# A change to a kernel

A Trainium2 kernel in raw Bass. Each change is traced through the code before it is run; then its result is given, and at the end why.

## The inputs

From the reference program:

~~~python
D_MODEL = 1024
BATCH = 1
SEQ = 512
DEPTH = 2
HEAD_DIM = 64
GRID_W = 64
NA_HEADS = 4
NA_WIN_ROWS = 8
NA_WIN_COLS = 16
DIL_HEADS = 6
DIL_PATTERNS = ((128, 1), (512, 4), (2048, 16))
DIL_Q_BLOCK = 128
CONV_CH = 384
CONV_WIDTH = 31
ROPE_THETA = 10000.0
NORM_EPS = 1e-6
NEG_INF = -1e30
NA_W = NA_HEADS * HEAD_DIM
DIL_W = DIL_HEADS * HEAD_DIM
D_MIX = NA_W + DIL_W + CONV_CH
D_IN = 4 * NA_W + 4 * DIL_W + 3 * CONV_CH
kernel_name = "hybrid_na_dilated_conformer_block"
_drawn_inputs = setup_inputs
def setup_inputs(seed: int = 0) -> dict:
    key = jax.random.key(seed)
    ks = jax.random.split(key, 13)
    f32 = jnp.float32
    x = jax.random.normal(ks[0], (BATCH, SEQ, D_MODEL), f32)
    norm_g = 1.0 + 0.01 * jax.random.normal(ks[1], (DEPTH, D_MODEL), f32)
    w_in = jax.random.normal(ks[2], (DEPTH, D_MODEL, D_IN), f32) * D_MODEL ** -0.5
    na_rpb = 0.02 * jax.random.normal(ks[3], (DEPTH, NA_HEADS, 2 * NA_WIN_ROWS - 1, 2 * NA_WIN_COLS - 1), f32)
    conv_w = jax.random.normal(ks[4], (DEPTH, CONV_WIDTH, CONV_CH), f32) * CONV_WIDTH ** -0.5
    conv_b = 0.01 * jax.random.normal(ks[5], (DEPTH, CONV_CH), f32)
    conv_ln_g = 1.0 + 0.01 * jax.random.normal(ks[6], (DEPTH, CONV_CH), f32)
    conv_ln_b = 0.01 * jax.random.normal(ks[7], (DEPTH, CONV_CH), f32)
    pw_w = jax.random.normal(ks[8], (DEPTH, CONV_CH, CONV_CH), f32) * CONV_CH ** -0.5
    pw_b = 0.01 * jax.random.normal(ks[9], (DEPTH, CONV_CH), f32)
    w_out = jax.random.normal(ks[10], (DEPTH, D_MIX, D_MODEL), f32) * D_MIX ** -0.5
    final_g = 1.0 + 0.01 * jax.random.normal(ks[11], (D_MODEL,), f32)
    return {"x": x, "norm_g": norm_g, "w_in": w_in, "na_rpb": na_rpb, "conv_w": conv_w,
            "conv_b": conv_b, "conv_ln_g": conv_ln_g, "conv_ln_b": conv_ln_b, "pw_w": pw_w,
            "pw_b": pw_b, "w_out": w_out, "final_g": final_g}
def setup_inputs(seed=0):
    import zlib
    import numpy as np
    out = dict(_drawn_inputs(seed))
    spreads = {}
    factors = {'norm_g': 8.0,
     'na_rpb': 8.0,
     'conv_b': 8.0,
     'conv_ln_g': 8.0,
     'conv_ln_b': 8.0,
     'pw_b': 8.0,
     'final_g': 5.652}
    for name, (base, spread) in spreads.items():
        noise = np.random.default_rng([zlib.crc32(name.encode()), seed]).standard_normal(out[name].shape)
        drawn = base * np.exp(spread * noise) if base else spread * noise
        out[name] = __import__('jax').numpy.asarray(drawn.astype(out[name].dtype))
    for name, factor in factors.items():
        out[name] = (out[name] * factor).astype(out[name].dtype)
    return out
~~~

## The kernel

This version passes the check below. Parts that the changes do not touch are left out, as marked.

~~~python
from contextlib import ExitStack
import numpy as np
import concourse.bass as bass
from concourse import mybir
F32 = mybir.dt.float32
F32R = mybir.dt.float32r
ALU = mybir.AluOpType
ACT = mybir.ActivationFunctionType
P = 128
SEQ = 512
D = 1024
DEPTH = 2
GRID_W = 64
ROWS = SEQ // GRID_W
HD = 64
NA_HEADS, DIL_HEADS = 4, 6
WIN_COLS = 16
PATTERNS = ((128, 1), (512, 4), (2048, 16))
CLASSES = PATTERNS[1][1]
REACH = PATTERNS[0][0] // 2
CONV_CH = 384
TAPS = 31
HALO = TAPS // 2
EPS = 1e-6
NEG = -1e30
KD = D // P
# ... lines 27 to 40 stand in the diff
RAW = 4
AHEAD = SPL - 2
# ... lines 43 to 48 stand in the diff
DPAIRS = DIL_HEADS // 2
UPP = 8
UNITS = PAIRS * UPP
# ... lines 52 to 60 left out
NKEY = ROWS * NAW
BLK = 32
NA_STEP = P // 2
NA_BLOCKS = (SEQ - P) // NA_STEP + 1
# ... lines 65 to 71 stand in the diff
P_G, P_W, P_B = 0, 8, 8 + CT * TAPS
P_LG, P_LB, P_PB = P_B + CT, P_B + 2 * CT, P_B + 3 * CT
TOGETHER = 2
PARTS = [(0, 0, 2), (1, 0, 2), (0, 2, 5), (1, 2, 5), (0, 5, KD), (1, 5, KD), (2, 0, KD // 2), (2, KD // 2, KD)]
FIRST = 3
ON_SCALAR = 1
PARTS_AT = {0: [0], 1: [1], 2: [2, 3], 5: [4, 5], KD: [6, 7]}
X_GROUPS = [(0, 1), (1, 2), (2, 3), (3, 5), (5, 6), (6, 8)]
X_ORDER = [list(range(KD))] + [[2, 3, 4, 0, 5, 6, 1, 7]] * (DEPTH - 1)
# ... lines 81 to 97 left out
def build(nc, xT, w_in, w_pw, w_out, prm, gfin, nabias, lncnt, rope, out):
    with ExitStack() as ctx:
        def sb(name, shape, dt=F32):
            return ctx.enter_context(nc.sbuf_tensor(name, shape, dt))
        def bank(name):
            return ctx.enter_context(nc.psum_tensor(name, [P, SEQ], F32))
        def sem(name):
            return ctx.enter_context(nc.semaphore(name))
        x = sb("x", [P, KD, SEQ])
        act_hi = sb("act_hi", [P, KD, SEQ], F32R)
        act_lo = sb("act_lo", [P, KD, SEQ], F32R)
        y = sb("y", [P, KD, SEQ])
        w_hi = sb("w_hi", [P, SPL, KD, P], F32R)
# ... lines 111 to 121 stand in the diff
        acc2 = ub[:, CT * (SEQ + 2 * HALO):]
        s_hi = sb("s_hi", [P, CT, SEQ], F32R)
        s_lo = sb("s_lo", [P, CT, SEQ], F32R)
# ... lines 125 to 127 left out
        raw = pT[:, :, :, :].rearrange("p r a (b t) -> p (r a b) t", t=P).rearrange("p (r k) t -> p r k t", r=RAW)
        bias = sb("bias", [P, 2, NKEY])
        sq = sb("sq", [P, 2, SEQ])
        zs, zsw = sq[:, 0, :], sq[:, 1, :]
        ssq = sb("ssq", [P, SEQ])
        rstd = sb("rstd", [P, SEQ])
# ... lines 134 to 145 left out
        rcol = sb("rcol", [P, QT])
        ssum = sb("ssum", [P, 2 * QT])
        part = sb("part", [P, QT])
# ... lines 149 to 153 left out
        ob = misc
        raw_in = [sem(f"raw_in{i}") for i in range(RAW)]
        whi_in = [sem(f"whi_in{i}") for i in range(SPL)]
        wlo_in = [sem(f"wlo_in{i}") for i in range(SPL)]
# ... lines 158 to 167 left out
        hi_ready = sem("hi_ready")
        lo_ready = sem("lo_ready")
        part_in = [sem(f"part_in{i}") for i in range(len(PARTS))]
        part_hi = sem("part_hi")
# ... lines 172 to 176 left out
        tile_done = sem("tile_done")
        act_used = sem("act_used")
        acc_free = sem("acc_free")
# ... lines 180 to 188 left out
        qk_ready = sem("qk_ready")
# ... lines 190 to 199 left out
        pv_done = sem("pv_done")
        pair_final = sem("pair_final")
        th_ready = sem("th_ready")
        th_used = sem("th_used")
        hn_ready = sem("hn_ready")
# ... lines 205 to 210 stand in the diff
        x_blocks = sem("x_blocks")
        x_moved = sem("x_moved")
        gf_in = sem("gf_in")
        rows_done = sem("rows_done")
# ... lines 215 to 237 left out
        def landed(l, c):
            return 16 * sum(not by_engines(d % N_CH) for d in range(c % SPL, N_CH * l + c + 1, SPL))
# ... lines 240 to 248 left out
        def rows_of(c):
            return CT if N_IN <= c < N_IN + CT else KD
# ... lines 251 to 259 left out
        Y_OF_GATE = {"ag": 0, "bg": 2, "cg": 5}
        def emptied(l, c):
# ... lines 262 to 267 stand in the diff
            return IN_TILES.index(("bv", g) if g < DPAIRS else ("av", g - DPAIRS))
        def rope_of(c):
            kind, j = IN_TILES[c]
# ... lines 271 to 280 left out
        LAST_PAIR = ROW_PARTS[2]
        LAST = DEPTH - 1
# ... lines 283 to 297 stand in the diff
        P_MOVED, P_MOVED_TOO = ([16 * QUADS * n for n in BY_SP], [16 * QUADS * (QUADS - n) for n in BY_SP])
        PV_LOCAL = 39
# ... lines 300 to 318 stand in the diff
            if n < DUNITS:
                return prob[:, n % PROBS, 0:DKEY]
# ... lines 321 to 325 left out
        def x_turned(half):
            first, end = X_TILES[half]
# ... lines 328 to 336 left out
        block = ctx.enter_context(nc.Block())
        @block.sync
        def _(sp):
# ... lines 340 to 352 left out
            def load_part(i):
                c, part = part_of(i)
                sp.dma_start(raw[:, c, part, :], w_in[0, c][:, part, :]).then_inc(part_in[i], 16)
            def swap(l, r):
                sp.wait_ge(acc_free, emptied(l, IN_TILES.index(("bk" if r % 2 else "bq", r // 2))))
                for h in range(4):
# ... lines 359 to 389 stand in the diff
                for j in range(BY_SP[q]):
                    sp.dma_start(p_there(q)[BLK * j:BLK * (j + 1), NKEY * i:NKEY * (i + 1)],
                                 p_turned(q)[BLK * i:BLK * (i + 1), NKEY * j:NKEY * (j + 1)]).then_inc(p_moved[q], 16)
            def move_x(half, i):
                n = KD // 2 * QT * BLK
                sp.wait_ge(x_blocks, KD // 2 * (half + 1))
# ... lines 396 to 416 left out
            for l in range(DEPTH):
# ... lines 418 to 420 left out
                    load_next(l, c)
                for n in range(UNITS):
# ... lines 423 to 436 stand in the diff
                        move_p(l, *P_MOVES[n])
                for n in range(UNITS, max(P_MOVES) + 1):
                    move_p(l, *P_MOVES[n])
                if l == LAST:
                    sp.wait_ge(tile_done, N_CH * LAST + OUT0 + KD // 2)
                    sp.wait_ge(m_ready, UNITS * DEPTH)
# ... lines 443 to 451 left out
            for a in range(QT):
                sp.wait_ge(res_act, a + 1)
                sp.wait_ge(res_dve, a + 1)
                sp.dma_start(out[a, :, :], res[:, 2 * a:2 * a + 2, :]).then_inc(out_in, 16)
            sp.wait_ge(out_in, 16 * QT)
# ... lines 457 to 463 stand in the diff
                    if ready is not None:
                        pe.wait_ge(ready[0], ready[1] + i + 1)
                    nc.tensor.matmul(to[:, :], w_hi[:, slot, k, :], a_hi[:, k, :], start=i == 0, stop=False)
                    nc.tensor.matmul(to[:, :], w_lo[:, slot, k, :], a_hi[:, k, :], start=False, stop=False)
                    last = nc.tensor.matmul(to[:, :], w_hi[:, slot, k, :], a_lo[:, k, :], start=False, stop=i == K - 1)
# ... lines 469 to 472 left out
            def open_tile(l, c):
# ... lines 474 to 477 left out
                else:
                    pe.wait_ge(wlo_in[(N_CH * l + c) % SPL], landed(l, c))
                if c in (2, 3):
                    if l:
# ... lines 482 to 488 stand in the diff
                    pe.wait_ge(part_lo, part_with(c, first))
                products(c, act_hi, act_lo, first, end, order=X_ORDER[l], ready=ready)
            def first_products(i):
                for c in range(TOGETHER):
# ... lines 493 to 503 stand in the diff
                if kps[0] == 0 and half == 0:
                    pe.wait_ge(m_ready, UNITS * DEPTH)
                elif kps[0] == 0:
                    pe.wait_ge(pt_ready, DUNITS * DEPTH)
                    pe.wait_ge(pair_final, PAIRS * DEPTH)
                    pe.wait_ge(acc_free, emptied(LAST, N_IN + 2))
                ks = [2 * kp + kk for kp in kps for kk in range(2)]
                for i, a in ([(i, a) for a in range(QT) for i in ks] if ks[-1] == KD - 1 else
                             [(i, a) for i in ks for a in range(QT)]):
# ... lines 513 to 521 stand in the diff
                    last = nc.tensor.matmul(to[:, :], act_lo[:, k, rows], w_hi[:, slot, w, :], start=False,
                                            stop=i == KD - 1)
                    if half and i == KD - 1:
                        last.then_inc(rows_done, 1)
                if not half or ks[-1] < KD - 1:
                    last.then_inc(tile_done, 1)
# ... lines 528 to 531 left out
            def norm_col(l, k, adds):
                take_misc(l, k)
                pe.wait_ge(add_done, adds)
                for a in range(QT):
                    last = nc.tensor.matmul(misc[:, a * P:a * P + 1], ssq[:, a * P:(a + 1) * P], ones[:, 0:1],
                                            start=True, stop=True)
                last.then_inc(misc_ready, 1)
            def norm_bc(l, k, roots):
                take_misc(l, k)
                pe.wait_ge(pow_ready, roots)
                for a in range(QT):
                    last = nc.tensor.transpose(misc[:, a * P:(a + 1) * P], rcol[:, a:a + 1].to_broadcast([P, P]),
                                               ident[:, :])
                last.then_inc(misc_ready, 1)
            def scores(l, n):
                g, _, b = unit(n)
                if n % UPP == 0:
                    if g < DPAIRS:
                        pe.wait_ge(qk_ready, ROPES * l + 2 * (g + 1))
                    else:
                        pe.wait_ge(acc_free, emptied(l, IN_TILES.index(("ak", g - DPAIRS))))
                if n:
# ... lines 554 to 573 stand in the diff
                        for r in range(QUADS):
                            for h in range(2):
                                last = product(b, r, h, 0, NKEY,
                                               lambda t: t[:, ROWS * NA_LO[b]:ROWS * NA_LO[b] + NKEY])
                                if r == QUADS - 1:
                                    last.then_inc(s_ready, 1)
            def turn(l, n):
# ... lines 581 to 584 left out
                for i in range(DKEY // P):
                    last = nc.tensor.transpose(tp[:, i * P:(i + 1) * P],
# ... lines 587 to 593 stand in the diff
                else:
# ... lines 595 to 600 stand in the diff
                    pe.wait_ge(pair_final, PAIRS * l + g)
                if g < DPAIRS:
                    def of_class(t, r):
# ... lines 604 to 616 stand in the diff
                    for b in range(QT):
                        there = p_there(UPP // BATCH * (g - DPAIRS) + b // 2).rearrange("p (i u h t) -> p u h i t", i=QUADS,
                                                                                    u=BATCH, t=BLK)
                        for half in range(2):
                            for i in range(QUADS):
                                last = nc.tensor.matmul(ob[BLK * i:BLK * (i + 1), b * P:(b + 1) * P],
# ... lines 623 to 633 left out
            for l in range(DEPTH):
# ... lines 635 to 684 left out
                for c in range(N_IN + CT + 2, N_CH):
                    open_tile(l, c)
                    products(c, act_hi, act_lo, order=X_ORDER[l + 1], used=act_used if c == N_CH - 1 else None)
        @block.scalar
        def _(act):
# ... lines 690 to 703 stand in the diff
                    (split_hi if by_engines(f[1]) else negate)(*f)
            def x_there(l, k):
                if l == 0:
                    act.wait_ge(x_in[next(i for i, (first, end) in enumerate(X_GROUPS) if first <= k < end)], 16)
                else:
                    act.wait_ge(acc_free, x_tile(l, k))
# ... lines 710 to 732 left out
            def tanh(l, key, src):
                i = TH_SEQ.index(key)
                act.wait_ge(th_used, TH_L * l + i)
                nc.scalar.activation(th[:, :], src, ACT.Tanh).then_inc(th_ready, 1)
            def exps(l, n):
# ... lines 738 to 743 stand in the diff
            def empty_turn(l, n):
                g, h, b = unit(n)
                act.wait_ge(t_ready, DUNITS * l + n + 1)
                if n % UPP == 0 and g:
                    act.wait_ge(pv_done, PAIRS * l + g)
# ... lines 749 to 768 left out
            def load_first(to, src, done):
                act.dma_start(to, src).then_inc(done, 16)
            c, part = part_of(ON_SCALAR)
            load_first(par[:, :], prm[0], par_in)
            load_first(raw[:, c, part, :], w_in[0, c][:, part, :], part_in[ON_SCALAR])
            act.wait_ge(consts, 2)
            nc.scalar.activation(th[:, 0:1], ones[:, 0:1], ACT.Copy).then_inc(tables, 1)
# ... lines 776 to 782 stand in the diff
                        first_hi(pt)
                    if i == 0:
# ... lines 785 to 795 left out
                for c in range(PRE):
                    split_next(l, c)
                    kind, j = IN_TILES[c]
                    if kind == "cb":
                        mid = u[:, j, HALO:HALO + SEQ]
                        act.wait_ge(acc_free, emptied(l, c))
                        nc.scalar.activation(mid, mid, ACT.Tanh).then_inc(cbt_ready, 1)
                for n in range(SLOTS):
                    if LAG < n <= DUNITS + LAG:
                        empty_turn(l, n - LAG - 1)
                    if n < UNITS:
# ... lines 807 to 812 stand in the diff
                    elif n < SLOTS - 1:
                        split_next(l, N_IN + n - UNITS)
# ... lines 815 to 852 left out
        @block.gpsimd
        def _(pool):
# ... lines 855 to 866 stand in the diff
                    load_hi(*f)
            def lo_next(l, c):
# ... lines 869 to 943 left out
        def _(dve):
# ... lines 945 to 960 left out
            def scaled_by_column(dst, c, factor):
                def view(a):
                    return a.rearrange("p (r c) -> p c r", c=GRID_W)
# ... lines 964 to 972 stand in the diff
                if kind == "cb":
                    scaled(u[:, j, HALO:HALO + SEQ], c, 0.5).then_inc(acc_free, 1)
                elif kind == "ca":
                    half = y[:, KD - CT + j, :]
                    scaled(half, c, 0.5).then_inc(acc_free, 1)
                    dve.wait_ge(acc_free, emptied(l, c))
                    dve.wait_ge(cbt_ready, CT * l + j + 1)
                    mid = u[:, j, HALO:HALO + SEQ]
                    nc.vector.scalar_tensor_tensor(out=mid, in0=mid, scalar=1.0, in1=half, op0=ALU.add,
                                                   op1=ALU.mult).then_inc(u_ready, 1)
                elif kind in ("bq", "bk"):
                    scaled(zs, c, HD ** -0.5 if kind == "bq" else 1.0).then_inc(acc_free, 1)
                    dve.wait_ge(acc_free, emptied(l, c))
                    is_k = kind == "bk"
                    if j or l:
# ... lines 988 to 1004 stand in the diff
                    ins = nc.vector.tensor_tensor(queries[:, (DPAIRS + j) % 2, :].rearrange("p (b r c) -> p r b c", b=QT, r=ROWS),
                                                  by_block(bank_of(c)[:, :]), by_block(rstd[:, :]), ALU.mult)
                    ins.then_inc(acc_free, 1)
                elif kind == "ak":
                    scaled_by_column(keys[:, (DPAIRS + j) % 2, :], c, HD ** -0.5).then_inc(acc_free, 1)
                else:
                    scaled(y[:, Y_OF_GATE[kind] + j, :], c, 0.5).then_inc(acc_free, 1)
            def rotated(l, r):
# ... lines 1013 to 1027 stand in the diff
                else:
                    dve.wait_ge(x_moved, X_MOVED)
                to = ub[:, 0:KD // 2 * SEQ].rearrange("p (j k a t) -> p k a j t", j=QUADS, k=KD // 2, t=BLK)
# ... lines 1031 to 1033 left out
            def conv_taps(l, first, count):
                for i in range(first, min(first + count, STEPS)):
                    j, t = divmod(i, TAPS + 1)
                    dst = (y[:, KD - CT + j, :], acc2[:, :])[t % 2]
# ... lines 1038 to 1041 left out
                    src = u[:, j, t % TAPS:t % TAPS + SEQ]
# ... lines 1043 to 1054 left out
            def maxima(l, n):
# ... lines 1056 to 1061 left out
                if g < DPAIRS:
                    w, add = DKEY, cnt[:, DKEY * b:DKEY * (b + 1)]
                else:
                    w, m = NKEY, BIASES * l + n - DUNITS
                    dve.wait_ge(bias_in[m % BIAS_RING], 16 * (m // BIAS_RING + 1))
                    add = bias_of(m)
# ... lines 1068 to 1070 left out
            def turn_p(l, n):
                dve.wait_ge(p_ready, UNITS * l + n + 1)
                q, u = divmod(n - DUNITS, BATCH)
# ... lines 1074 to 1080 stand in the diff
                dve.wait_ge(e_ready, UNITS * l + n + 1)
                nc.vector.reciprocal(rden[:, n % 4:n % 4 + 1], den[:, n % 4:n % 4 + 1]).then_inc(r_ready, 1)
            def silu(l, key, t):
                dve.wait_ge(th_ready, TH_L * l + TH_SEQ.index(key) + 1)
                nc.vector.scalar_tensor_tensor(out=t, in0=th[:, :], scalar=1.0, in1=t, op0=ALU.add,
                                               op1=ALU.mult).then_inc(th_used, 1)
            def gated(l, g):
# ... lines 1088 to 1091 left out
                if g < DPAIRS:
                    t = t.rearrange("p (b a r) -> p b a r", b=QT, r=CLASSES)
                    o = ob[:, :].rearrange("p (b r a) -> p b a r", b=QT, r=CLASSES)
                    ins = nc.vector.tensor_tensor(t, o, t, ALU.mult)
# ... lines 1096 to 1116 left out
            def add_squares(l, i):
                dve.wait_ge(sq_ready, SQ_L * l + i + 1)
                if i >= 2:
                    dve.wait_ge(add_done, ADD_L * l + i - 1)
                nc.vector.tensor_tensor(ssq[:, :], sq[:, 0, :] if i == 1 else ssq[:, :], sq[:, i % 2, :],
# ... lines 1122 to 1129 stand in the diff
            def weights_next(l, c):
                f = follows(l, c + AHEAD)
                if f is not None and by_engines(f[1]) and (f[0] or f[1] >= EARLY):
# ... lines 1133 to 1295 left out
def dil_table():
    r, a = np.meshgrid(np.arange(CLASSES), np.arange(PCLS), indexing="ij")
    r, a = r.ravel(), a.ravel()
# ... lines 1299 to 1305 stand in the diff
        count = np.zeros(diff.shape, np.int64)
        for w, d in PATTERNS:
            count += (np.abs(diff) <= (w // 2) // d * d) & (diff % d == 0)
# ... lines 1309 to 1312 left out
    half = HD // 2
# ... lines 1314 to 1324 left out
    first = np.clip(col - WIN_COLS // 2, 0, GRID_W - WIN_COLS)
# ... lines 1326 to 1359 left out
~~~

## The check

Each version is built for the chip and then run in the instruction-level simulator with its race detector on. The run must end, and the outputs must be finite and agree with the reference within bounds. A version can fail by a data race, a semaphore race, a deadlock, NaN or inf, wrong values, a read of memory that it has not written, or a refusal by the build. The simulator fills memory that was never written with NaN and refuses most reads of bytes that still belong to an earlier tile.

## Change 1, to the kernel above

~~~diff
--- before.py
+++ after.py
@@ -27,14 +27,15 @@
 CT = CONV_CH // P
 QT = SEQ // P
 IN_TILES = [("cb", 0), ("bq", 0), ("ca", 0), ("bk", 0), ("cb", 1), ("ca", 1), ("bq", 1), ("cb", 2), ("bk", 1),
-            ("ca", 2), ("bv", 0), ("bq", 2), ("bg", 0),
-            ("bk", 2), ("bv", 1), ("bg", 1), ("bv", 2),
+            ("bv", 0), ("bv", 1), ("bq", 2), ("bg", 0),
+            ("bk", 2), ("ca", 2), ("bg", 1), ("bv", 2),
             ("aq", 0), ("ak", 0), ("av", 0), ("bg", 2),
             ("aq", 1), ("ak", 1), ("av", 1), ("ag", 0),
             ("ag", 1), ("cg", 0), ("cg", 1), ("cg", 2)]
 PART_AT = {"aq": 0, "ak": 256, "av": 512, "ag": 768, "bq": 1024, "bk": 1408, "bv": 1792, "bg": 2176,
            "ca": 2560, "cb": 2944, "cg": 3328}
 N_IN = len(IN_TILES)
+V_GROUPS = [(0, 1), (2,)]
 PRE = 9
 N_CH = N_IN + CT + KD
 SPL = 5
@@ -43,6 +44,8 @@
 CAST_AHEAD = SPL - 1
 RAW_AHEAD = AHEAD + RAW
 assert N_CH % SPL == 0
+def slot_of(c):
+    return (c + 1) % SPL
 def by_engines(c):
     return c < PRE
 PAIRS = 5
@@ -65,7 +68,10 @@
 PCLS = P // CLASSES
 NEAR = 2 * P
 DKEY = NEAR + P
-NEAR_LO = [min(max(P * b - REACH, 0), SEQ - NEAR) // CLASSES for b in range(QT)]
+NEAR_BLOCKS = [(0, 1), (1, QT), (2, QT + 1), (2, 3)]
+NEAR_RUNS = [[(0, 0, NEAR)], [(0, P, P + REACH), (P + REACH, REACH, REACH)],
+             [(0, 2 * P, P + REACH), (P + REACH, P + REACH, REACH)], [(0, 2 * P, NEAR)]]
+V_FAR = QT + 2
 assert BLK == PCLS and all(d == 1 or d % CLASSES == 0 for _, d in PATTERNS)
 BIASES, BIAS_RING, BIAS_AT = UNITS - DUNITS, 6, 14
 PREP = 8 + CT * TAPS + 4 * CT
@@ -111,11 +117,10 @@
         w_lo = sb("w_lo", [P, SPL, KD, P], F32R)
         queries = sb("q", [P, 2, SEQ])
         keys = sb("k", [P, 2, SEQ])
-        v = sb("v", [P, 2, 4, NA_BLOCKS * BLK])
-        v_far = sb("v_far", [P, 2, 4, CLASSES * BLK])
+        v = sb("v", [P, 2, V_FAR + CLASSES, P])
         vs = sb("vs", [P, 2, SEQ])
         vT, vB = vs[:, 0, :], vs[:, 1, :]
-        v_way = nc.dram_tensor("v_way", (DEPTH, PAIRS, BLK, P // BLK, SEQ), F32, kind="Internal").ap()
+        v_way = nc.dram_tensor("v_way", (DEPTH, PAIRS, P * SEQ), F32, kind="Internal").ap()
         zc = sb("zc", [P, 2, SEQ])
         ub = sb("ub", [P, CT * (SEQ + 2 * HALO) + SEQ])
         u = ub[:, 0:CT * (SEQ + 2 * HALO)].rearrange("p (j t) -> p j t", j=CT)
@@ -205,6 +210,7 @@
         shi_ready = sem("shi_ready")
         slo_ready = sem("slo_ready")
         dve_own = sem("dve_own")
+        v_mixed = sem("v_mixed")
         v_blocks = sem("v_blocks")
         v_stored = sem("v_stored")
         v_moved = [sem(f"v_moved{i}") for i in range(2)]
@@ -262,6 +268,20 @@
             return ACC0 + N_CH * l + c + 1
         def x_tile(l, k):
             return emptied(l - 1, N_IN + CT + k)
+        def group_of(c):
+            if c >= N_IN or IN_TILES[c][0] != "bv":
+                return None
+            return next(gs for gs in V_GROUPS if IN_TILES[c][1] in gs)
+        def first_tile(gs):
+            return IN_TILES.index(("bv", gs[0]))
+        def last_use(c):
+            gs = group_of(c) if c >= 0 else None
+            return c if gs is None else first_tile(gs) + len(gs) - 1
+        def chunks_in(c):
+            gs = group_of(c)
+            n = QT // len(gs)
+            first = n * (c - first_tile(gs))
+            return range(first, first + n)
         def bank_of(c):
             return sc[c % 2] if c in (2, 3) else acc[c % 2]
         def v_tile(g):
@@ -283,15 +303,16 @@
         OUT0 = N_IN + CT
         ROOTS = 2 * DEPTH
         QUADS = P // BLK
-        NEAR_EVEN, NEAR_ODD = slice(0, QT * BLK), slice(QT * BLK, NA_BLOCKS * BLK)
-        V_STORED = 16 * QUADS
         def v_moves(g):
-            return 4 * QUADS if g < DPAIRS else QUADS
+            return 1 if g < DPAIRS else QUADS
+        def rows_there(l, g):
+            return emptied(l, IN_TILES.index(("bv", next(gs for gs in V_GROUPS if g in gs)[-1])))
         def v_landed(l, g):
             pairs = [(m, p) for m in range(l + 1) for p in range(PAIRS) if p % 2 == g % 2 and (m, p) <= (l, g)]
             return sum(16 * v_moves(p) for _, p in pairs)
-        V_STORES = {4: 0, 12: 1, 16: 2, 23: 3, 31: 4}
-        V_LOADS = {5: 0, 13: 1, 17: 2, 24: 3, 36: 4}
+        V_STORES = {4: (0, 1), 16: (2,), 23: (3,), 31: (4,)}
+        V_LOADS = {4: 0, 8: 1, 18: 2, 24: 3, 36: 4}
+        V_MIXES = {6: 0, 8: 1, 18: 2}
         X_TILES = [(0, KD // 2), (KD // 2, KD)]
         BY_SP = [QUADS // 2] * (LOCAL // BATCH - 1) + [QUADS - 1]
         P_MOVES = {30 + 4 * q + i: (q, i) for q in range(LOCAL // BATCH) for i in range(QUADS)}
@@ -300,19 +321,11 @@
         X_BLOCKS = {26: 0}
         X_MOVES = {27 + i: (0, i) for i in range(QUADS)}
         X_MOVED = 16 * QUADS * QUADS
-        def v_buf(g):
-            return zs if g == 1 else vB
-        def v_blocked(g):
-            if g < DPAIRS:
-                return v_buf(g).rearrange("p (m j t) -> p m j t", j=QUADS, t=BLK)
-            return v_buf(g).rearrange("p (z m t) -> p m z t", z=2, t=BLK)
-        def by_class(t):
-            return t.rearrange("p (r a) -> p r a", r=CLASSES)
         def in_order(t):
             return t.rearrange("p (a r) -> p r a", r=CLASSES)
-        def near_block(b, half):
-            first, odd = divmod(NEAR_LO[b] + PCLS * half, PCLS)
-            return first + (QT if odd else 0)
+        def blocks(g):
+            return v[:, g % 2].rearrange("p m f -> p (m f)")[:, 0:QUADS * NA_BLOCKS * BLK].rearrange("p (i c) -> p i c",
+                                                                                                   i=QUADS)
         def na_block(b, half):
             return ROWS * NA_LO[b] // NA_STEP + 2 * half
         def p_of(n):
@@ -359,31 +372,25 @@
                     o = 32 * (h ^ 1)
                     sp.dma_start(zsw[32 * h:32 * h + 32, :], zs[o:o + 32, :]).then_inc(swap_in, 16)
             def store_v(l, g):
-                sp.wait_ge(v_blocks, PAIRS * l + g + 1)
-                for i in range(QUADS):
-                    sp.dma_start(v_way[l, g, :, i, :], v_buf(g)[BLK * i:BLK * (i + 1), :]).then_inc(v_stored, 16)
+                if g < DPAIRS:
+                    sp.wait_ge(acc_free, rows_there(l, g))
+                    to = v_way[l, g].rearrange("(c p f) -> p c f", c=QT, p=P)
+                    sp.dma_start(to, v[:, g % 2, 0:QT, :]).then_inc(v_stored, 16)
+                else:
+                    sp.wait_ge(v_blocks, (PAIRS - DPAIRS) * l + g - DPAIRS + 1)
+                    sp.dma_start(v_way[l, g].rearrange("(p t) -> p t", p=P), vB).then_inc(v_stored, 16)
             def load_v(l, g):
-                sp.wait_ge(v_stored, V_STORED * (PAIRS * l + g + 1))
-                if PAIRS * l + g >= 2:
-                    sp.wait_ge(pv_done, PAIRS * l + max(g - 1, 0))
+                sp.wait_ge(v_stored, 16 * (PAIRS * l + g + 1))
+                if g < DPAIRS:
+                    t = v_way[l, g].rearrange("(a r f) -> a r f", r=CLASSES, f=P)
+                    sp.dma_start(v[:, g % 2, V_FAR:, :], t).then_inc(v_moved[g % 2], 16)
+                    return
+                sp.wait_ge(pv_done, PAIRS * l + g - 1)
                 for j in range(QUADS):
-                    to = v[BLK * j:BLK * (j + 1), g % 2]
-                    if g < DPAIRS:
-                        half = BLK // 2
-                        low = NEAR_ODD.stop - NEAR_ODD.start
-                        t = v_way[l, g].rearrange("p i (j c) -> j p i c", j=QUADS)
-                        sp.dma_start(to[:, :, NEAR_EVEN], t[j]).then_inc(v_moved[g % 2], 16)
-                        sp.dma_start(to[0:half, :, NEAR_ODD], t[j][half:BLK, :, 0:low]).then_inc(v_moved[g % 2], 16)
-                        sp.dma_start(to[half:BLK, :, NEAR_ODD], t[j][0:half, :, BLK:BLK + low])\
-                            .then_inc(v_moved[g % 2], 16)
-                        t = v_way[l, g].rearrange("p i (r j c) -> j p (i r) c", r=CLASSES, j=QUADS)[j]
-                        sp.dma_start(v_far[BLK * j:BLK * (j + 1), g % 2].rearrange("p i (r c) -> p (i r) c", r=CLASSES), t)\
-                            .then_inc(v_moved[g % 2], 16)
-                    else:
-                        first = BLK * (j // 2)
-                        t = v_way[l, g].rearrange("p i (z c) -> z p i c", z=2)[j % 2]
-                        t = t[:, :, first:first + BLK * NA_BLOCKS]
-                        sp.dma_start(to[:, :, 0:BLK * NA_BLOCKS], t).then_inc(v_moved[g % 2], 16)
+                    first = BLK * (j // 2)
+                    t = v_way[l, g].rearrange("(i p z c) -> z p i c", i=QUADS, p=BLK, z=2)[j % 2]
+                    t = t[:, :, first:first + BLK * NA_BLOCKS]
+                    sp.dma_start(blocks(g)[BLK * j:BLK * (j + 1)], t).then_inc(v_moved[g % 2], 16)
             def move_p(l, q, i):
                 sp.wait_ge(p_blocks, LOCAL * l + BATCH * (q + 1))
                 sp.wait_ge(pv_done, PAIRS * l + DPAIRS)
@@ -423,14 +430,14 @@
                     c, ends = tile_at(n)
                     if ends and (r := rope_of(c)) is not None:
                         swap(l, r)
+                    for g in V_STORES.get(n, ()):
+                        store_v(l, g)
+                    if n in V_LOADS:
+                        load_v(l, V_LOADS[n])
                     if BIAS_AT <= n < BIAS_AT + BIAS_RING:
                         load_bias(l, n - BIAS_AT)
                     if DUNITS + 2 <= n < DUNITS + 2 + BIASES - BIAS_RING:
                         load_bias(l, n - DUNITS - 2 + BIAS_RING)
-                    if n in V_STORES:
-                        store_v(l, V_STORES[n])
-                    if n in V_LOADS:
-                        load_v(l, V_LOADS[n])
                     if l == LAST and n in X_MOVES:
                         move_x(*X_MOVES[n])
                     if n in P_MOVES:
@@ -457,7 +464,7 @@
         @block.tensor
         def _(pe):
             def products(c, a_hi, a_lo, first=0, end=None, order=None, ready=None, used=None):
-                slot, to, K = c % SPL, bank_of(c), rows_of(c)
+                slot, to, K = slot_of(c), bank_of(c), rows_of(c)
                 end = K if end is None else end
                 for i in range(first, end):
                     k = i if order is None else order[i]
@@ -482,7 +489,36 @@
                         pe.wait_ge(m_ready, UNITS * l)
                 else:
                     pe.wait_ge(acc_free, emptied(l, c - (4 if c in (4, 5) else 2)))
+            def v_products(l, c, half):
+                gs, base, chunks = group_of(c), slot_of(first_tile(group_of(c))), chunks_in(c)
+                width = P * len(gs)
+                mine = chunks[half * len(chunks) // 2:(half + 1) * len(chunks) // 2]
+                def weights(w, k):
+                    return w[:, base:base + len(gs), k, :]
+                for m in mine:
+                    at = width * (m - chunks[0])
+                    to, rows = bank_of(c)[:, at:at + width], slice(m * P, (m + 1) * P)
+                    for i, k in enumerate(X_ORDER[l]):
+                        nc.tensor.matmul(to, act_hi[:, k, rows], weights(w_hi, k), start=m == chunks[0] and i == 0,
+                                         stop=False)
+                        nc.tensor.matmul(to, act_lo[:, k, rows], weights(w_hi, k), start=False, stop=False)
+                    if m == 0:
+                        for t in range(len(gs)):
+                            pe.wait_ge(wlo_in[(first_tile(gs) + t) % SPL], landed(l, first_tile(gs) + t))
+                    for i, k in enumerate(X_ORDER[l]):
+                        last = nc.tensor.matmul(to, act_hi[:, k, rows], weights(w_lo, k), start=False,
+                                                stop=m == chunks[-1] and i == KD - 1)
+                if half:
+                    last.then_inc(tile_done, 1)
             def in_tile(l, c, first=0, end=KD, ready=None):
+                if (gs := group_of(c)) is not None:
+                    if c == first_tile(gs) and first == 0:
+                        for t in range(len(gs)):
+                            pe.wait_ge(whi_in[(c + t) % SPL], landed(l, c + t))
+                    if first == 0:
+                        pe.wait_ge(acc_free, emptied(l, c - 2))
+                    v_products(l, c, first // (KD // 2))
+                    return
                 if first == 0:
                     open_tile(l, c)
                 elif l == 0 and c < FIRST:
@@ -493,11 +529,11 @@
                     to, part = bank_of(c), part_with(c, i)
                     pe.wait_ge(part_hi, part)
                     pe.wait_ge(xhi_ready, i + 1)
-                    nc.tensor.matmul(to[:, :], w_hi[:, c, i, :], act_hi[:, i, :], start=i == 0, stop=False)
+                    nc.tensor.matmul(to[:, :], w_hi[:, slot_of(c), i, :], act_hi[:, i, :], start=i == 0, stop=False)
                     pe.wait_ge(part_lo, part)
-                    nc.tensor.matmul(to[:, :], w_lo[:, c, i, :], act_hi[:, i, :], start=False, stop=False)
+                    nc.tensor.matmul(to[:, :], w_lo[:, slot_of(c), i, :], act_hi[:, i, :], start=False, stop=False)
                     pe.wait_ge(xlo_ready, i + 1)
-                    last = nc.tensor.matmul(to[:, :], w_hi[:, c, i, :], act_lo[:, i, :], start=False, stop=i == KD - 1)
+                    last = nc.tensor.matmul(to[:, :], w_hi[:, slot_of(c), i, :], act_lo[:, i, :], start=False, stop=i == KD - 1)
                     if i == KD - 1:
                         last.then_inc(tile_done, 1)
             def row_products(half, kps):
@@ -513,9 +549,9 @@
                     if half == 0:
                         pe.wait_ge(ylo_ready, KD * LAST + i + 1)
                     c, w = OUT0 + KD // 2 * half + i // 2, slice(QT * (i % 2), QT * (i % 2 + 1))
-                    slot = c % SPL
+                    slot = slot_of(c)
                     if a == 0 and i % 2 == 0:
-                        pe.wait_ge(wlo_in[slot], landed(LAST, c))
+                        pe.wait_ge(wlo_in[c % SPL], landed(LAST, c))
                     to, rows, k = ROW_BANKS[half][a], slice(a * P, (a + 1) * P), K_ORDER[i]
                     nc.tensor.matmul(to[:, :], act_hi[:, k, rows], w_hi[:, slot, w, :], start=i == 0, stop=False)
                     nc.tensor.matmul(to[:, :], act_hi[:, k, rows], w_lo[:, slot, w, :], start=False, stop=False)
@@ -554,20 +590,19 @@
                     pe.wait_ge(m_ready, UNITS * l + n)
                 def product(b, r, h, first, end, keys_of):
                     own, rows = slice(HD * h, HD * (h + 1)), slice(BLK * r, BLK * (r + 1))
+                    q = queries[own, g % 2, b * P:(b + 1) * P]
                     return nc.tensor.matmul(sc[2 * (b % 2) + h][rows, first:end],
-                                            queries[own, g % 2, b * P + BLK * r:b * P + BLK * (r + 1)],
+                                            in_order(q)[:, r] if g < DPAIRS else q[:, rows],
                                             keys_of(keys[own, g % 2, :]), start=True, stop=True)
                 for b in range(b, b + 2):
                     if g < DPAIRS:
-                        def near(t):
-                            t = t.rearrange("p (r a) -> p r a", r=CLASSES)[:, :, NEAR_LO[b]:NEAR_LO[b] + 2 * PCLS]
-                            return t.rearrange("p r (u a) -> p u r a", u=2)
+                        for at, first, width in NEAR_RUNS[b]:
+                            for r in range(CLASSES):
+                                for h in range(2):
+                                    product(b, r, h, at, at + width, lambda t: t[:, first:first + width])
                         for r in range(CLASSES):
                             for h in range(2):
-                                product(b, r, h, 0, NEAR, near)
-                        for r in range(CLASSES):
-                            for h in range(2):
-                                last = product(b, r, h, NEAR, DKEY, lambda t: t[:, P * r:P * (r + 1)])
+                                last = product(b, r, h, NEAR, DKEY, lambda t: in_order(t)[:, r])
                                 if r == CLASSES - 1:
                                     last.then_inc(s_ready, 1)
                     else:
@@ -587,7 +622,9 @@
                                                prob[:, n % PROBS, i * P:(i + 1) * P], ident[:, :])
                 last.then_inc(t_ready, 1)
             def v_of(g, i, block):
-                return v[:, g % 2, i, BLK * block:BLK * (block + 1)]
+                if g < DPAIRS:
+                    return v[:, g % 2, block, BLK * i:BLK * (i + 1)]
+                return blocks(g)[:, i, BLK * block:BLK * (block + 1)]
             def values(l, g):
                 if g < DPAIRS:
                     pe.wait_ge(pt_ready, DUNITS * l + UPP * (g + 1))
@@ -595,6 +632,8 @@
                     for q in range(UPP // BATCH * (g - DPAIRS), UPP // BATCH * (g - DPAIRS + 1)):
                         pe.wait_ge(p_moved[q], P_MOVED[q] * (l + 1))
                         pe.wait_ge(p_moved_too[q], P_MOVED_TOO[q] * (l + 1))
+                if g < DPAIRS:
+                    pe.wait_ge(v_mixed, DPAIRS * l + g + 1)
                 pe.wait_ge(v_moved[g % 2], v_landed(l, g))
                 pe.wait_ge(misc_free, MISC_L * l + USES_BEFORE[g])
                 if g >= 1:
@@ -604,13 +643,13 @@
                         return t.rearrange("p (b r a) -> p r b a", b=QT, r=CLASSES)[:, r]
                     for r in range(CLASSES):
                         for i in range(QUADS):
-                            nc.tensor.matmul(of_class(ob[BLK * i:BLK * (i + 1), :], r), v_far[:, g % 2, i, BLK * r:BLK * (r + 1)],
+                            nc.tensor.matmul(of_class(ob[BLK * i:BLK * (i + 1), :], r), v_of(g, i, V_FAR + r),
                                              of_class(pT[:, BLK * i // HD, 2, :], r), start=r == 0, stop=False)
                     for b in range(QT):
                         for half in range(2):
                             for i in range(QUADS):
                                 last = nc.tensor.matmul(ob[BLK * i:BLK * (i + 1), b * P:(b + 1) * P],
-                                                        v_of(g, i, near_block(b, half)),
+                                                        v_of(g, i, NEAR_BLOCKS[b][half]),
                                                         pT[:, BLK * i // HD, half, b * P:(b + 1) * P], start=False,
                                                         stop=(b, half) == (QT - 1, 1))
                 else:
@@ -690,14 +729,14 @@
             def negate(l, c):
                 K = rows_of(c)
                 act.wait_ge(whi_in[c % SPL], landed(l, c))
-                nc.scalar.activation(w_lo[:, c % SPL, 0:K, :], w_hi[:, c % SPL, 0:K, :].bitcast(F32), ACT.Copy,
+                nc.scalar.activation(w_lo[:, slot_of(c), 0:K, :], w_hi[:, slot_of(c), 0:K, :].bitcast(F32), ACT.Copy,
                                      scale=-1.0).then_inc(neg_ready, 1)
             def split_hi(l, c):
                 m = nth(l, c) - 1
                 if N_CH * l + c >= SPL:
                     act.wait_ge(tile_done, N_CH * l + c - SPL + 1)
                 act.wait_ge(raw_in[m % RAW], 16 * (m // RAW + (m % RAW >= FIRST)))
-                nc.scalar.activation(w_hi[:, c % SPL, :, :], raw[:, m % RAW, :, :], ACT.Copy).then_inc(hi_ready, 1)
+                nc.scalar.activation(w_hi[:, slot_of(c), :, :], raw[:, m % RAW, :, :], ACT.Copy).then_inc(hi_ready, 1)
             def split_next(l, c):
                 f = follows(l, c + AHEAD)
                 if f is not None and (f[0] or f[1] >= EARLY):
@@ -738,6 +777,11 @@
                 act.wait_ge(m_ready, UNITS * l + n + 1)
                 nc.scalar.activation(p_of(n), p_of(n), ACT.Exp, scale=-1.0, bias=nmx[:, n % 4:n % 4 + 1],
                                      accum_out=den[:, n % 4:n % 4 + 1]).then_inc(e_ready, 1)
+            def mix(l, g):
+                act.wait_ge(acc_free, rows_there(l, g))
+                for rows, first in ((slice(P // 2, P), 0), (slice(0, P // 2), 2)):
+                    ins = nc.scalar.activation(v[rows, g % 2, QT:V_FAR, :], v[rows, g % 2, first:first + 2, :], ACT.Copy)
+                ins.then_inc(v_mixed, 1)
             def norm(l, n):
                 act.wait_ge(r_ready, UNITS * l + n + 1)
                 nc.scalar.activation(p_of(n), p_of(n), ACT.Copy, scale=rden[:, n % 4:n % 4 + 1]).then_inc(p_ready, 1)
@@ -776,7 +820,7 @@
             def first_hi(i):
                 c, part = part_of(i)
                 act.wait_ge(part_in[i], 16)
-                nc.scalar.activation(w_hi[:, c, part, :], raw[:, c, part, :], ACT.Copy).then_inc(part_hi, 1)
+                nc.scalar.activation(w_hi[:, slot_of(c), part, :], raw[:, c, part, :], ACT.Copy).then_inc(part_hi, 1)
             for l in range(DEPTH):
                 for i in range(KD):
                     for pt in PARTS_AT.get(i, ()) if l == 0 else ():
@@ -807,6 +851,8 @@
                         exps(l, n)
                     if 0 < n <= UNITS:
                         norm(l, n - 1)
+                    if n in V_MIXES:
+                        mix(l, V_MIXES[n])
                     if n < UNITS:
                         if n % 2 == 0:
                             split_next(l, tile_at(n)[0])
@@ -855,12 +901,12 @@
             def load_hi(l, c):
                 src, K = chunk_src(l, c)
                 if N_CH * l + c >= SPL:
-                    pool.wait_ge(tile_done, N_CH * l + c - SPL + 1)
-                pool.dma_start(w_hi[:, c % SPL, 0:K, :], src).then_inc(whi_in[c % SPL], 16)
+                    pool.wait_ge(tile_done, N_CH * l + last_use(c - SPL) + 1)
+                pool.dma_start(w_hi[:, slot_of(c), 0:K, :], src).then_inc(whi_in[c % SPL], 16)
             def load_lo(l, c):
                 src, K = chunk_src(l, c)
                 pool.wait_ge(neg_ready, nth(l, c))
-                pool.dma_start(w_lo[:, c % SPL, 0:K, :], src, accum_op=ALU.add).then_inc(wlo_in[c % SPL], 16)
+                pool.dma_start(w_lo[:, slot_of(c), 0:K, :], src, accum_op=ALU.add).then_inc(wlo_in[c % SPL], 16)
             def hi_next(l, c):
                 f = follows(l, c + CAST_AHEAD)
                 if f is not None and not by_engines(f[1]):
@@ -964,9 +1010,18 @@
                 return nc.vector.scalar_tensor_tensor(out=dst.rearrange("p (c r) -> p c r", c=GRID_W),
                                                       in0=view(bank_of(c)[:, :]), scalar=factor, in1=view(rstd[:, :]),
                                                       op0=ALU.mult, op1=ALU.mult)
-            def scaled_by_class(dst, c, factor):
-                return nc.vector.scalar_tensor_tensor(out=by_class(dst), in0=in_order(bank_of(c)[:, :]), scalar=factor,
-                                                      in1=in_order(rstd[:, :]), op0=ALU.mult, op1=ALU.mult)
+            def empty_rows(l, c):
+                gs, chunks = group_of(c), chunks_in(c)
+                if c == first_tile(gs) and PAIRS * l + gs[-1] >= 2:
+                    dve.wait_ge(pv_done, PAIRS * l + max(gs[-1] - 1, 0))
+                width, buf = P * len(gs), slice(gs[0] % 2, gs[0] % 2 + len(gs))
+                for m in chunks:
+                    at = width * (m - chunks[0])
+                    ins = nc.vector.tensor_scalar(v[:, buf, m, :],
+                                                  bank_of(c)[:, at:at + width].rearrange("p (g f) -> p g f", g=len(gs)),
+                                                  rcol[:, m:m + 1], None, ALU.mult)
+                    if m == chunks[-1]:
+                        ins.then_inc(acc_free, 1)
             def empty_tile(l, c):
                 kind, j = IN_TILES[c]
                 dve.wait_ge(tile_done, N_CH * l + c + 1)
@@ -988,17 +1043,18 @@
                         dve.wait_ge(qk_ready, ROPES * l + 2 * j - 1 + is_k)
                     nc.vector.tensor_tensor(zc[:, int(is_k), :], zs, cs[:, 0, :], ALU.mult).then_inc(dve_own, 1)
                     own[0] += 1
-                elif kind in ("bv", "av"):
-                    g = j if kind == "bv" else DPAIRS + j
-                    if PAIRS * l + g:
-                        dve.wait_ge(v_blocks, PAIRS * l + g)
-                    (scaled_by_class if kind == "bv" else scaled_by_column)(vT, c, 1.0).then_inc(acc_free, 1)
+                elif kind == "bv":
+                    empty_rows(l, c)
+                elif kind == "av":
+                    before = (PAIRS - DPAIRS) * l + j
+                    if before:
+                        dve.wait_ge(v_blocks, before)
+                    scaled_by_column(vT, c, 1.0).then_inc(acc_free, 1)
                     dve.wait_ge(acc_free, emptied(l, c))
-                    before = {0: (l - 1, PAIRS - 1), 2: (l, 0), 3: (l, 2), 4: (l, 3)}.get(g)
-                    if before is not None and before[0] >= 0:
-                        dve.wait_ge(v_stored, V_STORED * (PAIRS * before[0] + before[1] + 1))
-                    nc.vector.transpose(v_blocked(g), vT.rearrange("p (m j t) -> p m j t", m=v_blocked(g).shape[1],
-                                                                         t=BLK)).then_inc(v_blocks, 1)
+                    if before:
+                        dve.wait_ge(v_stored, 16 * (PAIRS * l + j * (DPAIRS + 1)))
+                    nc.vector.transpose(vB.rearrange("p (z m t) -> p m z t", z=2, t=BLK),
+                                        vT.rearrange("p (m z t) -> p m z t", z=2, t=BLK)).then_inc(v_blocks, 1)
                 elif kind == "aq":
                     def by_block(a):
                         return a.rearrange("p (r b c) -> p r b c", b=QT, r=ROWS)
@@ -1013,15 +1069,8 @@
                 dve.wait_ge(t2_ready, ROPES * l + r + 1)
                 dve.wait_ge(dve_own, own[0])
                 z = zc[:, r % 2, :]
-                if r % 2:
-                    to = by_class(keys[:, r // 2 % 2, :])
-                    ins = nc.vector.tensor_tensor(to, in_order(z), in_order(zsw), ALU.add)
-                else:
-                    def by_block(a):
-                        return a.rearrange("p (b a r) -> p b r a", b=QT, r=CLASSES)
-                    to = queries[:, r // 2 % 2, :].rearrange("p (b r a) -> p b r a", b=QT, r=CLASSES)
-                    ins = nc.vector.tensor_tensor(to, by_block(z), by_block(zsw), ALU.add)
-                ins.then_inc(qk_ready, 1)
+                to = (keys if r % 2 else queries)[:, r // 2 % 2, :]
+                nc.vector.tensor_tensor(to, z, zsw, ALU.add).then_inc(qk_ready, 1)
             def turn_blocks(half):
                 if half == 0:
                     dve.wait_ge(conv_step, STEPS * DEPTH)
@@ -1074,7 +1123,7 @@
                 if n == DUNITS:
                     dve.wait_ge(t_ready, DUNITS * (l + 1))
                 if u == 0 and q == 2:
-                    dve.wait_ge(v_stored, V_STORED * PAIRS * (l + 1))
+                    dve.wait_ge(v_stored, 16 * PAIRS * (l + 1))
                 to = p_turned(q).rearrange("p (j u h t) -> p u h j t", j=QUADS, u=BATCH, t=BLK)[:, u]
                 nc.vector.transpose(to, p_of(n).rearrange("p (h j t) -> p h j t", j=QUADS, t=BLK)).then_inc(p_blocks, 1)
             def reciprocal(l, n):
@@ -1122,8 +1171,8 @@
                                         ALU.add).then_inc(add_done, 1)
             def weights_lo(l, c, first, end):
                 m = nth(l, c) - 1
-                return nc.vector.tensor_tensor(w_lo[:, c % SPL, first:end, :], raw[:, m % RAW, first:end, :],
-                                               w_hi[:, c % SPL, first:end, :], ALU.subtract)
+                return nc.vector.tensor_tensor(w_lo[:, slot_of(c), first:end, :], raw[:, m % RAW, first:end, :],
+                                               w_hi[:, slot_of(c), first:end, :], ALU.subtract)
             def split_weights(l, c):
                 dve.wait_ge(hi_ready, nth_split(l, c))
                 weights_lo(l, c, 0, KD).then_inc(lo_ready, 1)
@@ -1299,7 +1348,7 @@
     tables = []
     for b in range(QT):
         query = CLASSES * (PCLS * b + a) + r
-        near = [CLASSES * (NEAR_LO[b] + PCLS * half + a) + r for half in range(2)]
+        near = [np.arange(first, first + width) for _, first, width in NEAR_RUNS[b]]
         key = np.broadcast_to(np.concatenate(near), (P, NEAR))
         key = np.concatenate([key, CLASSES * np.arange(P)[None, :] + r[:, None]], 1)
         diff = key - query[:, None]
~~~

### Trace

1. The hunks, in order.
   - IN_TILES is reordered and V_GROUPS added; `slot_of(c) = (c + 1) % SPL`.
   - NEAR_LO becomes NEAR_BLOCKS and NEAR_RUNS, with V_FAR = 6.
   - `v` becomes [P, 2, 10, P], `v_far` goes, and `v_way` is flat per pair. Semaphore v_mixed is new.
   - Helpers group_of, first_tile, last_use and chunks_in arrive. `v_moves` changes, and so do V_STORES and V_LOADS; V_MIXES is new.
   - store_v and load_v are rewritten on sync, and their place in the unit loop moves.
   - TensorE gets v_products, new weight slots, natural-order score operands and new value blocks.
   - ScalarE gets `mix`. GpSimd's load_hi waits through last_use.
   - VectorE gets empty_rows, a plain rotated(), and changed waits for av. The count table follows NEAR_RUNS.

2. Tile counts. IN_TILES has 9 + 4 + 4 + 4 + 4 + 4 = 29 entries, so N_CH = 29 + 3 + 8 = 40, divisible by 5. bv 0 and bv 1 sit at c = 9 and 10, with slots 10 % 5 = 0 and 11 % 5 = 1. These are adjacent, so `w[:, base:base + len(gs), k, :]` is legal. bv 2 is c = 16, slot 2, width 128.

3. Are the group's weights overwritten early? Tile 9 computes chunks 0, 1 and tile 10 chunks 2, 3, both from slots 0 and 1. load_hi(14) rewrites slot 0 and waits `last_use(9) + 1` = 11 tiles, and load_hi(15) waits 11 also. Both cover tile 10. Semaphore indices remain c % SPL consistently while only the storage is rotated. Closed.

4. Accumulation in tile 9. The output is 2 chunks x 256 columns = 512 fp32, one bank. `start=m == chunks[0] and i == 0` clears the bank's bits. Chunk 1 writes columns 256 to 511, whose bits are clear, so its first product overwrites. Half 0 computes m = 0, half 1 computes m = 1 and then increments tile_done. For c = 16 the halves take m = 0, 1 and m = 2, 3. The TensorE calls that pick the halves are left out; `tile_at(n)` with `ends`, and 20 tiles over 40 units, agree with two calls per tile.

5. empty_rows. For m = 0, input columns 0:256 are viewed as g = 2, f = 128 and written to `v[:, 0:2, 0, :]`, scaled by `rcol[:, 0:1]`. Rows are tokens now, and norm_bc transposes the same rcol into row scales, so the factor matches. For l = 1 the first group waits pv_done >= 5, so both buffers are free; bv 2 waits 5l + 1, so pair 0 is finished with buffer 0. The increment of acc_free is on the last chunk of each tile. No fault here.

6. Near keys and mix. For b = 1, NEAR_RUNS gives columns 0 to 191 keys 128 to 319 and columns 192 to 255 keys 64 to 127. NEAR_BLOCKS is (1, 4). mix puts chunk 0's rows 64 to 127 into block 4's upper half and chunk 2's rows 0 to 63 into its lower half, which is keys 256 to 319 and then 64 to 127. They agree. For b = 2, block 5 holds keys 384 to 447 and 192 to 255; the runs give the same. Is the half-block written before it is read? values waits `v_mixed` at 3l + g + 1, and one increment follows the second ScalarE copy on a strict FIFO engine. Closed for g = 0, 1, 2.

7. Far values. `(a r f)` with r = 4 places token 4a + r, feature f at partition a, block 6 + r. The store writes (c p f), token 128c + p. The layouts match. Local pairs use 4 * 7 * 32 = 896 of 1280 columns, and load_v(3) waits pv_done 5l + 2, which frees buffer 1; load_v(4) waits 5l + 3, which frees buffer 0.

8. The store and load protocol at n = 4. Sync runs `for g in V_STORES.get(n, ())` with (0, 1). Both stores wait on the same `rows_there`, since pairs 0 and 1 share tile 10. So the queue receives, back to back:
   - store 0: `sp.dma_start(to, v[:, 0, 0:QT, :]).then_inc(v_stored, 16)`
   - store 1: the same for buffer 1, also `v_stored, 16`.

   `V_LOADS[4] = 0` then issues load_v(l, 0), which waits `v_stored >= 16 * (5l + 1)`. In layer 0 that is 16, while two transfers worth 32 are in flight.

9. Does anything make that 16 mean store 0? Both stores are on the sync queue, and no wait stands between them. The Trainium skill (DMA: Bandwidth & Descriptors) states that a DMA's increment is made of up to 16 separate engine completions, and that with two in flight on one semaphore the later one's early completions can fill the count. It also says completion is not FIFO per issuing engine. Thus 16 can be reached with, for example, 15 parts of store 0 and 1 part of store 1. load_v(0) then reads `v_way[0, 0]` while part of it is unwritten. In layer 1 the target is 96, and the stores begin from 80 with 32 pending: the same case.

10. The old code, for contrast. Store 0 issued four transfers and load 0 waited for all 64; store 1 came at n = 12, after load 0's wait at n = 5. Every printed v_stored wait named the full total issued before it. That property is lost only at n = 4. load_v(1) at n = 8 waits 32 and has all of 32 issued. Store 2 at n = 16 follows it, and load 2 waits 48, again the full total.

11. Remaining v_stored waits. VectorE's av, j = 0, l = 1 waits 16 * 5 = 80, all of layer 0. For j = 1 it waits 16 * (5l + 4), after stores 0 to 3; store 4 needs the v_blocks increment that follows this wait. p turning waits 80(l + 1). None is ambiguous.

12. Far-load counts. v_moves is 1, 1, 1, 4, 4: v_landed(0, 0) = 16, (0, 2) = 32, (0, 4) = 96 for parity 0; each next load of that parity waits on pv_done or on data ordered after it. No second ambiguity is found.

13. Weighing. Layout, weight slots and bank use hold on the printed lines. The certain defect is the n = 4 wait: two unordered DMA increments of one semaphore can meet the target meant for the first, on every schedule, because issue order alone creates it. The unordered DRAM read is its consequence. The forecast is a report of a semaphore race at load_v(0, 0); the remaining doubt is whether the simulator credits same-queue stores in order.

Verdict before the run: it fails with a semaphore race (chance of passing: 17 in 100).

### Result

The version failed with a semaphore race.

~~~text
SemaphoreRace: SP (I-103) waits for semaphore $189 v_stored >= 16, which can be met by SP (I-99) (incremented it to 16) and also by SP (I-101) (incremented it to 32): on hardware the wait may pass after either.
~~~

## Trying a fix

Steps 8 and 9 already found it: SP (I-99) and SP (I-101) are stores 0 and 1, and load 0's wait on $189 v_stored >= 16 counts one of two open transfers. The wait has to cover every store that its `V_STORES` entry issues.

~~~diff
--- before.py
+++ after.py
@@ -381,5 +381,6 @@
                     sp.dma_start(v_way[l, g].rearrange("(p t) -> p t", p=P), vB).then_inc(v_stored, 16)
             def load_v(l, g):
-                sp.wait_ge(v_stored, 16 * (PAIRS * l + g + 1))
+                stored = next(gs[-1] for gs in V_STORES.values() if g in gs)
+                sp.wait_ge(v_stored, 16 * (PAIRS * l + stored + 1))
                 if g < DPAIRS:
                     t = v_way[l, g].rearrange("(a r f) -> a r f", r=CLASSES, f=P)
~~~

Load 0 now waits for 32 in layer 0 and 112 in layer 1, the full total issued; loads 1 to 4 keep their targets. Both stores precede the wait on sync and need only tile 10's emptying, so no new cycle appears. Later stores follow these waits. The remaining risk is a second fault that the early stop hid, in the left-out callers of the new tiles or in the rewritten layouts. Chance of passing: 77 in 100.

The patched version passed the check.

The run confirms that the wait for both stores removes the reported race and that no further fault stops this check; the patched version was not run on a chip. The patch cures the fault but adds more order than needed: load 0 reads `v_way[l, 0]` alone, yet now waits for store 1, which gives up that overlap. The cause's "has to cover every store" is too strong: two semaphores, or store 1 after load 0's wait, would also do.

## Why change 1 failed

The rule is in the Trainium skill on DMA bandwidth and descriptors: a DMA runs on up to 16 engines that finish independently and count separately toward its 16, so two DMAs in flight on one semaphore can fill each other's count. An uncounted increment is safe when it is ordered after the wait, or after the increments counted. Before the change, load 0's own wait stood ahead of store 1. By that skill rule a chip would be harmed too: load 0 could read `v_way` before store 0 has fully landed (not run).

The trace in hindsight. The trace's forecast was right. Steps 8 and 9 decided it, and the message settles step 13's doubt whether same-queue stores are credited in order: for this wait on `v_stored`, the increments of the two stores are not.

Step 10 is false: "Every printed v_stored wait named the full total issued before it". In the old code, VectorE's wait at bv 2 named `(l, 0)`, so 64 * (5l + 1), which is 64 in layer 0, while store 1 could already be issued, for a total of 128. What kept it unambiguous was load 0's wait for 64 at n = 5, ahead of store 1 at n = 12. Step 10's "That property is lost only at n = 4" is false as well: in the new code VectorE's av, j = 0, wait in layer 1 names 80, while layer 1's stores 0 to 2 can already be issued, for a total of 128. Load 4's wait for 80 at n = 36 of layer 0, ahead of those stores, keeps it unambiguous, and the patched version leaves both waits as they are.

Step 9's "no wait stands between them" is not literally true: store 1 begins with its own `sp.wait_ge(acc_free, rows_there(l, g))`. That wait names the count that store 0's wait has already met, so it does not hold store 1 until store 0 has landed, and the step's conclusion stands.

Step 4 rested on left-out TensorE calls.

To carry over. When DMAs share one semaphore, compare each wait's target with the total of all increments that can be issued before the wait passes. Where the target is short of that total, each uncounted DMA must be ordered after the wait or after the increments that the wait counts; otherwise raise the target to the total or use separate semaphores.
